# A change to a kernel

A Trainium2 kernel in raw Bass. Each change is traced through the code before it is run; then its result is given, and at the end why.

## The inputs

From the reference program:

~~~python
D_MODEL = 1024
BATCH = 1
SEQ = 512
DEPTH = 1
N_META = 16
BLOCK_Q = 128
EPS = 1e-6
NEG_INF = -1e30
SSM_WIDTH = D_MODEL // 2
SSM_GROUP = 16
SSM_GROUPS = SSM_WIDTH // SSM_GROUP
SSM_STATE = 64
DT_MIN = 1e-3
DT_MAX = 1e-1
ATT_HEADS = 4
QK_DIM = 64
V_DIM = 2 * QK_DIM
ATT_WIDTH = ATT_HEADS * V_DIM
QK_COLS = ATT_HEADS * 2 * QK_DIM
IN_COLS = SSM_WIDTH + 2 * QK_COLS + ATT_WIDTH + 2 * D_MODEL
SPLITS = (SSM_WIDTH,
          SSM_WIDTH + QK_COLS,
          SSM_WIDTH + 2 * QK_COLS,
          SSM_WIDTH + 2 * QK_COLS + ATT_WIDTH,
          SSM_WIDTH + 2 * QK_COLS + ATT_WIDTH + D_MODEL)
D_FF = ((8 * D_MODEL // 3 + 127) // 128) * 128
CONV_W = 3
DEPTH_2 = 2
GLA_HEADS = 4
GLA_DK = D_MODEL // 2 // GLA_HEADS
GLA_DV = D_MODEL // GLA_HEADS
GLA_GATE_RANK = 16
GLA_TAU = 16.0
GLA_CHUNK = 64
NSA_HEADS = 16
NSA_GROUPS = 4
NSA_HPG = NSA_HEADS // NSA_GROUPS
NSA_HEAD_DIM = D_MODEL // NSA_HEADS
CMP_BLOCK = 32
CMP_STRIDE = 16
CMP_HIDDEN = 256
SLC_BLOCK = 64
def setup_inputs(seed=0):
    out = dict(first_inputs(seed))
    for name, value in second_inputs(seed + 1).items():
        if name != "x":
            out[name + "_2"] = value
    return out
def setup_inputs(seed=0):
    import zlib
    import numpy as np
    out = dict(_drawn_inputs(seed))
    spreads = {}
    factors = {'ssm_a_re': 200.0,
     'ssm_glu_b': 8.0,
     'conv_b': 3.193,
     'gla_norm_g_2': 3.464,
     'nsa_cmp_pe_2': 3.792,
     'ssm_a_im': 10.739,
     'ssm_log_dt': 2.73,
     'ssm_b_re': 11.721,
     'ssm_b_im': 19.061,
     'ssm_c_re': 11.363,
     'ssm_c_im': 14.065}
    for name, (base, spread) in spreads.items():
        noise = np.random.default_rng([zlib.crc32(name.encode()), seed]).standard_normal(out[name].shape)
        drawn = base * np.exp(spread * noise) if base else spread * noise
        out[name] = __import__('jax').numpy.asarray(drawn.astype(out[name].dtype))
    for name, factor in factors.items():
        out[name] = (out[name] * factor).astype(out[name].dtype)
    return out
~~~

## The kernel

This version passes the check below. Parts that the changes do not touch are left out, as marked.

~~~python
from contextlib import ExitStack, contextmanager
import itertools
import math
import numpy as np
import concourse.bass as bass
from concourse import mybir
F32 = mybir.dt.float32
I32 = mybir.dt.int32
U32 = mybir.dt.uint32
F32R = mybir.dt.float32r
ALU = mybir.AluOpType
ACT = mybir.ActivationFunctionType
AX = mybir.AxisListType
P = 128
D = 1024
KD = D // P
# ... lines 17 to 19 left out
HALF = T1 // 2
TT = SEQ // P
EPS = 1e-6
LN_EPS = 1e-5
# ... lines 24 to 31 left out
GH = 4
NH = 16
NG = 4
NCMP = 31
NE = 16
# ... lines 37 to 43 left out
SPLITS = 5
# ... lines 45 to 98 left out
        at, out = 0, {}
# ... lines 100 to 108 left out
        self.eng, self.sem, self.n = eng, sem, 0
# ... lines 110 to 133 left out
    def send(self, sp):
        while self.sent < len(self.parts) and (self.sent < RING or self.sent - RING in self.free):
            n = self.sent
            if n == self.held:
                break
            if n >= RING and self.free[n - RING]:
                sp.wait_ge(*self.free[n - RING])
            for view, src in self.parts[n]:
                sp.dma_start(view(self.slot(n)), src() if callable(src) else src).then_inc(self.landed[n % RING], 16)
            self.sent += 1
    def arrived(self, pe, n):
        pe.wait_ge(self.landed[n % RING], self.target[n])
class Split:
    def __init__(self, W, nc, ws, slabs, sizes, hi_done, lo_done, read_by):
        self.W, self.nc, self.ws, self.slabs, self.sizes = W, nc, ws, slabs, sizes
        self.hi_done, self.lo_done, self.read_by, self.slots = hi_done, lo_done, read_by, ws.shape[1]
    def part(self, q, y):
        return self.ws[:, q % self.slots, y, 0:self.sizes[q]].bitcast(F32R)
    def hi(self, act, q):
        self.W.arrived(act, self.slabs[q])
        if q >= self.slots:
            act.wait_ge(*self.read_by[q - self.slots])
        self.nc.scalar.copy(self.part(q, 0), self.W.slot(self.slabs[q])[:, 0:self.sizes[q]]).then_inc(self.hi_done, 1)
    def lo(self, dve, q):
        dve.wait_ge(self.hi_done, q + 1)
        self.nc.vector.tensor_tensor(self.part(q, 1), self.W.slot(self.slabs[q])[:, 0:self.sizes[q]],
                                     self.ws[:, q % self.slots, 0, 0:self.sizes[q]], ALU.subtract).then_inc(self.lo_done, 1)
        self.W.retired_by(self.slabs[q], self.lo_done, q + 1)
    def both(self, pe, q, view):
        pe.wait_ge(self.lo_done, q + 1)
        return [view(self.part(q, y)) for y in range(2)]
# ... lines 165 to 179 left out
class Program:
    def __init__(self, nc, A, places1, places2, root):
        self.nc, self.A, self.p1, self.p2, self.root, self.stage_sems = nc, A, places1, places2, root, []
        self.ps = root.enter_context(nc.psum_tensor("ps", [P, 8, 512], F32))
        self.ring = self.sb(root, "ring", [P, RING, 2048])
        self.ident = self.sb(root, "ident", [P, P])
# ... lines 186 to 190 left out
        self.s5_y = nc.dram_tensor("s5_y", (4, P, C8, NB8), F32).ap()
# ... lines 192 to 198 stand in the diff
        self.W.held = self.n_moe[0][NGRP * EG][0]
# ... lines 200 to 207 left out
        self.W.free = {n: None for n in self.W.free}
    def sem(self, name):
        s = self.nc.alloc_semaphore(name=name)
        self.stage_sems.append(s)
        return s
    def sems(self, tag, *names):
        return [self.sem(f"{tag}_{x}") for x in names]
    def sb(self, ctx, name, shape, dt=F32):
        return ctx.enter_context(self.nc.sbuf_tensor(name, shape, dt))
    def const(self, which, name):
        a, b = (self.p1 if which == 1 else self.p2)[name]
        return self.A[f"const{which}"][:, a:b]
    def fm_slabs(self, w, c0, n, width=256):
        k = w.shape[0] // P
        return [self.W.add((slab_view(k, width), w[:, c0 + i * width:c0 + (i + 1) * width]
                            .rearrange("(k p) w -> p k w", p=P))) for i in range(n)]
    def tm_slabs(self, w, c0=0):
# ... lines 225 to 231 left out
        for it in range(len(units) + 2):
# ... lines 233 to 250 left out
    def weight_order(self):
# ... lines 252 to 266 left out
        self.n_gr = self.fm_slabs(w, 2064, 4)
# ... lines 268 to 275 stand in the diff
        self.n_no = self.tm_slabs(A["nsa_w_out_2"][0])
# ... lines 277 to 279 left out
        for bank, a, b in spans:
# ... lines 281 to 309 left out
    def tm_product(self, pe, slabs, lhsT, done, before=0, bank_free=None):
# ... lines 311 to 362 left out
    def norm_stage(self, tag, tiles, src, dst, dstT, kind, gam, bet, eps, loads=(), to_dram=None, dstT_lo=None):
        nc, ps, W = self.nc, self.ps, self.W
        with self.new_stage() as ctx:
# ... lines 366 to 368 left out
            st = self.lst if kind == "summed" else self.sb(ctx, tag + "_st", [P, 5, 8])
            epsb = self.lneps if kind == "summed" else self.sb(ctx, tag + "_eps", [P, 1])
            loaded, epsset, centred, rs, normed, turned, evac, lo_out, dve_own, act_own = self.sems(
                tag, "loaded", "epsset", "centred", "rs", "normed", "turned", "evac", "lo_out", "dve_own", "act_own")
            read = evac if dstT_lo is None else lo_out
# ... lines 374 to 376 left out
            @block.scalar
# ... lines 378 to 391 stand in the diff
                        link(nc.scalar.activation(junk[0:r], src[0:r, t, :], ACT.Square, **off,
                                                  accum_out=st[0:r, 0, t:t + 1]))
                    link(nc.scalar.activation(st[:, 1, 0:n], st[:, 0, 0:n], ACT.Ln, bias=epsb[:], scale=1 / D))
                    nc.scalar.activation(st[:, 2, 0:n], st[:, 1, 0:n], ACT.Exp, scale=-0.5).then_inc(rs, 1)
# ... lines 396 to 403 left out
            def _(dve):
# ... lines 405 to 425 left out
                    dve.wait_ge(centred, n)
# ... lines 427 to 434 stand in the diff
                        if i >= 2:
                            dve.wait_ge(turned, 2 * (i - 1))
# ... lines 437 to 444 stand in the diff
                        lo_part(i - 1)
# ... lines 446 to 471 left out
    def residual(self, link, t, new, centred, scale=ALPHA):
        st, y = self.lst, self.h[:, t, :].rearrange("p (a c) -> p a c", a=2)
        link(self.nc.vector.scalar_tensor_tensor(y, y, scale, new, ALU.mult, ALU.add, accum_out=st[:, 3, t:t + 1]))
        self.nc.vector.tensor_scalar(st[:, 4, t:t + 1], st[:, 3, t:t + 1], -1 / D, None, ALU.mult).then_inc(centred, 1)
    def squares(self, act, junk, centred):
        for t in range(TT):
            act.wait_ge(centred, t + 1)
            if t:
# ... lines 480 to 485 stand in the diff
            sb = self.sb
            ident = self.ident
# ... lines 488 to 555 left out
            KT = [(META, 0)] + [(P, META + P * t) for t in range(TT)]
# ... lines 557 to 1049 left out
    def attend_stage(self, m):
        nc, ps, W = self.nc, self.ps, self.W
        units = [(hd, i) for hd in range(H1) for i in range(TT + 1)]
        shape = [(META, META, 0)] + [(P, META + P * i, META + P * (i - 1)) for i in range(1, TT + 1)]
        KT = [(META, 0)] + [(P, META + P * t) for t in range(TT)]
# ... lines 1055 to 1224 left out
    def mix_stage(self, m):
        nc, ps, W, A, h = self.nc, self.ps, self.W, self.A, self.h
        with self.new_stage() as ctx:
# ... lines 1228 to 1243 left out
            KT = [(P, META + P * t, t) for t in range(TT)] + [(META, 0, TT)]
# ... lines 1245 to 1410 left out
        nc, ps, W, A, h = self.nc, self.ps, self.W, self.A, self.h
# ... lines 1412 to 1500 left out
        nc, ps, W, h = self.nc, self.ps, self.W, self.h
# ... lines 1502 to 1520 left out
        A, sb = self.A, self.sb
# ... lines 1522 to 1560 left out
    def gla_project(self, m):
        nc, ps, W, A, h = self.nc, self.ps, self.W, self.A, self.h
        with self.new_stage() as ctx:
# ... lines 1564 to 1793 left out
            def _(dve):
# ... lines 1795 to 1838 left out
                for it in range(N + 6):
# ... lines 1840 to 1873 left out
                    if hd is not None:
                        for a in range(2):
                            dve.wait_ge(oh_done, 2 * hd + a + 1)
# ... lines 1877 to 1886 stand in the diff
                    pool.dma_start(to, frm).then_inc(loaded, 16)
                pool.wait_ge(st_done, 2 * N)
                for to, frm in m["ln_loads"]:
                    pool.dma_start(to, frm).then_inc(self.ln_in, 16)
# ... lines 1891 to 1903 left out
    def moe_stage(self, tag, units, next_held, xT, yb, first, ln_loads):
        nc, ps, W, A, h = self.nc, self.ps, self.W, self.A, self.h
        with self.new_stage() as ctx:
# ... lines 1907 to 1971 left out
            def _(pe):
                for t in range(TT + 2):
                    if t < TT:
                        pe.wait_ge(normed, t + 1)
                        for k in range(KD):
# ... lines 1977 to 1979 left out
                            ins = nc.tensor.transpose(ps[:, b, P * (k % 4):P * (k % 4) + P], h[:, t, k * P:(k + 1) * P], self.ident[:])
                            if k % 4 == 3:
# ... lines 1982 to 1988 stand in the diff
# ... lines 1989 to 1996 left out
                    if u >= 0:
                        pe.wait_ge(part_out, u + 1)
# ... lines 1999 to 2019 stand in the diff
# ... lines 2020 to 2100 left out
            def _(act):
# ... lines 2102 to 2111 stand in the diff
                    W.arrived(act, slabs[q])
# ... lines 2113 to 2232 left out
            def _(dve):
# ... lines 2234 to 2259 left out
                def lo_x(blk, q):
# ... lines 2261 to 2274 stand in the diff
                    dve.wait_ge(rh_done, t + 1)
                    V.tensor_tensor(rl[:, t].bitcast(F32R).rearrange("p (k q) -> p k q", k=KD), h[:, t, :].rearrange("p (q k) -> p k q", k=KD),
                                    rh[:, t].rearrange("p (k q) -> p k q", k=KD), ALU.subtract).then_inc(rl_done, 1)
                rest_x(0)
                rest_x(1)
# ... lines 2280 to 2286 stand in the diff
                link(V.tensor_tensor(high[:], two[:, :, :, 0], two[:, :, :, 1], ALU.max))
# ... lines 2288 to 2292 left out
                link(V.reduce_max(gm[:, 1], by4(eq, TT), AX.X))
# ... lines 2294 to 2301 stand in the diff
                                     thr.rearrange("p (g a k) -> p g a k", g=NGRP, a=NGRP), ALU.is_gt))
                link(V.reduce_sum(extra[:], above[:].rearrange("p (g x) -> p g x", g=NGRP), AX.X))
# ... lines 2304 to 2309 left out
                link(V.reduce_sum(slotf[:], by4(over, TT), AX.X))
# ... lines 2311 to 2316 stand in the diff
                link(V.tensor_tensor(w[:], sel[:], s[:], ALU.mult))
                link(V.tensor_tensor(by4(w), by4(w), gsel[:, 0:16].unsqueeze(2).broadcast_to([P, 16, 4]), ALU.mult))
# ... lines 2319 to 2388 left out
                for t in range(TT):
                    V.scalar_tensor_tensor(h[:, t, :], h[:, t, :], ALPHA, rows[:, t, 0:D], ALU.mult, ALU.add).then_inc(h_out, 1)
                V.memset(lst[:], 0.0).then_inc(h_out, 1)
                dve.wait_ge(h_out, TT + 2)
                rest_y(1)
# ... lines 2394 to 2399 stand in the diff
                    sp.dma_start(to, frm).then_inc(loaded, 16)
# ... lines 2401 to 2406 left out
        A, sb = self.A, self.sb
# ... lines 2408 to 2436 left out
    def nsa(self, xT, gb, next_loads):
        sb = self.sb
        m = {"xT": xT, "gb": gb, "ln_loads": next_loads}
        with ExitStack() as at:
            m.update({"qT": sb(at, "nqT", [P, KD, SEQ]), "kd": sb(at, "nkd", [P, 2, NG, SEQ]),
                      "vsw": sb(at, "nvsw", [P, TT, 512]), "gates": sb(at, "ngates", [P, TT, 48]),
                      "kcT": sb(at, "nkcT", [P, NG, NCMP])})
            flat = xT[:].rearrange("p k c -> p (k c)")
            m["kpair"] = [[flat[:, 1024 * (2 * kv + 1 - q):] for q in range(2)] for kv in range(2)]
            with ExitStack() as cc:
                m.update({"o": sb(cc, "no_o", [P, TT, D]), "xh": sb(cc, "nxh", [P, KD, SEQ]), "xl": sb(cc, "nxl", [P, KD, SEQ])})
                self.norm_stage("l1", TILES2, self.h, self.h, m["xh"], "summed", gb[:, 0], gb[:, 1], LN_EPS, dstT_lo=m["xl"])
# ... lines 2449 to 2454 stand in the diff
    def nsa_project(self, m):
        nc, ps, W, A = self.nc, self.ps, self.W, self.A
        with self.new_stage() as ctx:
# ... lines 2458 to 2466 left out
            loaded, pr_done, raw_out, sw_done, rope_done, kc_out, dup, paired, own, cosd, g_done, g_out, g_turned, v_done, v_out, hi_done, lo_done = \
                self.sems("np", "loaded", "pr_done", "raw_out", "sw_done", "rope_done", "kc_out", "dup", "paired", "own", "cos_done",
                          "g_done", "g_out", "g_turned", "v_done", "v_out", "hi_done", "lo_done")
            loads = [(cos, self.const(2, "cos")), (sin, self.const(2, "sin")), (swap[:], self.const(2, "swap"))]
            loads += [(pe_[64 * g:64 * g + 64, :], A["nsa_cmp_pe_2"].rearrange("o t d -> d (o t)")) for g in range(2)]
# ... lines 2472 to 2481 stand in the diff
            def _(pe):
                for it in range(NT + 1):
                    if it < NT:
                        kind, n, i, what = tiles[it]
# ... lines 2486 to 2494 left out
                    if u >= 0 and tiles[u][0] == "rope":
# ... lines 2496 to 2577 left out
                        V.tensor_tensor(m["qT"][:, what[1], :], t2[:, 0], t2[:, 1], ALU.add).then_inc(rope_done, 1)
# ... lines 2579 to 2588 left out
            def _(pool):
                for to, frm in loads:
# ... lines 2591 to 2597 stand in the diff
                        for gp in range(2):
                            for e in range(2):
                                for u in range(2):
# ... lines 2601 to 2609 stand in the diff
                sp.wait_ge(dup, 16 * 8)
                sp.wait_ge(paired, 16 * 32)
    def nsa_compress(self, m):
        nc, ps, W, A = self.nc, self.ps, self.W, self.A
        with self.new_stage() as ctx:
# ... lines 2615 to 2624 left out
            swap = sb(ctx, "cm_swap", [P, P])
# ... lines 2626 to 2631 stand in the diff
                     (cs[:, 0:NCMP], self.const(2, "coscmp")), (cs[:, NCMP:2 * NCMP], self.const(2, "sincmp")),
# ... lines 2633 to 2672 left out
            @block.scalar
# ... lines 2674 to 2679 stand in the diff
                nc.scalar.copy(h1[:].rearrange("p k (g n) -> p (k g) n", g=NG),
                               ps[:, 2, 0:256].rearrange("p (k n) -> p k n", n=32)[:, :, 0:NCMP]).then_inc(h1_out, 1)
# ... lines 2682 to 2692 left out
            def _(pool):
                nc.gpsimd.memset(h1v[:], 0.0).then_inc(zeroed, 1)
                nc.gpsimd.memset(m["vc"][:], 0.0).then_inc(zeroed, 1)
            @block.vector
# ... lines 2697 to 2702 stand in the diff
# ... lines 2703 to 2716 left out
                link(V.tensor_tensor(m["kcT"][:], by4(ps[:, 6, 0:C4]), table(1), ALU.mult))
                link(V.tensor_tensor(m["kcT"][:], m["kcT"][:], t1[:], ALU.add))
# ... lines 2719 to 2721 left out
    def nsa_attention(self, m):
        nc, ps, W = self.nc, self.ps, self.W
        with self.new_stage() as ctx:
            sb = self.sb
            qT, kd, vsw, gates, vc, pcT, kcT = m["qT"], m["kd"], m["vsw"], m["gates"], m["vc"], m["pcT"], m["kcT"]
# ... lines 2727 to 2748 stand in the diff
            self.n_ln += 1
            block = ctx.enter_context(nc.Block())
            def banks_free(pe):
                def free(t):
# ... lines 2753 to 2755 left out
                    elif t == 2:
                        pe.wait_ge(t_out, 2 * N)
                    elif t == 3:
                        pe.wait_ge(lo_out, KD)
# ... lines 2760 to 2778 stand in the diff
                        i = units[n][2]
                        for e in range(2):
                            pe.wait_ge(scaled, 2 * n + e + 1)
                            if n:
                                pe.wait_ge(t_out, 2 * n + e - 1)
# ... lines 2784 to 2795 stand in the diff
                        u, j, i = units[n]
                        bank = 6 + u % 2
                        if n % PAIR == 0 and u >= 2:
                            pe.wait_ge(lo_out, u - 1)
                        pe.wait_ge(t_out, 2 * n + 2)
                        c = 256 * j + 64 * (u // 2)
                        for b in range(i + 1):
                            for e in range(2):
# ... lines 2804 to 2837 stand in the diff
                        nk = P * (units[n][2] + 1)
                        if n >= 2:
# ... lines 2840 to 2846 stand in the diff
                        act.wait_ge(maxed, it + 1)
# ... lines 2848 to 2864 stand in the diff
# ... lines 2865 to 2870 left out
# ... lines 2871 to 2883 stand in the diff
                        s, nk = it % 2, P * (i + 1)
                        dve.wait_ge(s_done, it + 1)
                        V.tensor_reduce(st[:, it % 4, 0:2], ps[:, 2 * s:2 * s + 2, 0:nk], AX.X, ALU.max, negate=True)\
                            .then_inc(maxed, 1)
                    n = it - 1
                    if 0 <= n < N:
                        u, j, i = units[n]
                        q, nk = st[:, n % 4], P * (i + 1)
                        dve.wait_ge(exped, 2 * n + 2)
                        link(V.reciprocal(q[:, 4:6], q[:, 2:4]))
                        link(V.tensor_tensor(q[:, 6:8], q[:, 4:6],
                                             gates[:, i, 6 * u:6 * u + 6].rearrange("p (e c) -> p c e", c=3)[:, 1 + j], ALU.mult))
# ... lines 2896 to 2928 stand in the diff
# ... lines 2929 to 2931 left out
# ... lines 2932 to 2937 stand in the diff
                    nc.gpsimd.memset(pc[i], 0.0).then_inc(c_zeroed, 1)
                pool.wait_ge(pv_done, N)
# ... lines 2940 to 2975 left out
~~~

## The check

Each version is built for the chip and then run in the instruction-level simulator with its race detector on. The run must end, and the outputs must be finite and agree with the reference within bounds. A version can fail by a data race, a semaphore race, a deadlock, NaN or inf, wrong values, a read of memory that it has not written, or a refusal by the build. The simulator fills memory that was never written with NaN and refuses most reads of bytes that still belong to an earlier tile.

## Change 1, to the kernel above

~~~diff
--- before.py
+++ after.py
@@ -192,7 +192,7 @@
         self.y_slots = nc.dram_tensor("y_slots", (NB * P, D), F32).ap()
         self.W = Weights(self.ring, self.sems("slab_landed", *range(RING)), self.sem("slab_used"))
         self.out_stored = self.sem("out_stored")
-        self.ln_in, self.squared, self.n_ln = self.sem("ln_in"), self.sem("ln_squared"), 0
+        self.ln_in, self.squared, self.rooted, self.n_ln = self.sem("ln_in"), self.sem("ln_squared"), self.sem("ln_rooted"), 0
         self.stage_sems = []
         self.group = [None] * NX
         self.weight_order()
@@ -268,8 +268,8 @@
         self.n_go = self.tm_slabs(A["gla_w_out_2"][0])
         self.n_moe = [self.moe_slabs(0)]
         w = A["nsa_w_in_2"][0]
+        self.n_nkv = [self.fm_slabs(w, c, 1)[0] for c in (1024, 1280, 1536, 2048)]
         self.n_nq = self.fm_slabs(w, 0, 4)
-        self.n_nkv = [self.fm_slabs(w, c, 1)[0] for c in (1024, 1280, 1536, 2048)]
         self.n_gate = self.fm_slabs(w, 2560, 1, 48)[0]
         self.n_nv = [self.fm_slabs(w, c, 1)[0] for c in (1792, 2304)]
         self.n_cmp = [self.cmp_slabs(A["nsa_w_cmp_k1_2"][0]), self.cmp_slabs(A["nsa_w_cmp_v1_2"][0])]
@@ -378,14 +378,12 @@
             def _(act):
                 for to, frm in loads:
                     act.dma_start(to, frm).then_inc(loaded, 16)
-                if kind == "summed":
-                    act.wait_ge(self.squared, TT * self.n_ln)
-                elif kind:
+                if kind in ("rms", "ln"):
                     act.preload_act_table_set("natural_log_exp_and_others")
                     act.wait_ge(epsset, 2)
-                if kind:
+                if kind in ("rms", "ln"):
                     link = Chain(act, act_own)
-                    for i, (r, t, c0) in enumerate(tiles if kind != "summed" else ()):
+                    for i, (r, t, c0) in enumerate(tiles):
                         if kind == "ln":
                             act.wait_ge(centred, i + 1)
                         off = {"bias": st[0:r, 4, t:t + 1]} if kind == "ln" else {}
@@ -427,8 +425,9 @@
                 if loads:
                     dve.wait_ge(loaded, 16 * len(loads))
                 if kind == "summed":
-                    dve.wait_ge(self.ln_in, 32 * self.n_ln)
-                dve.wait_ge(rs, 1)
+                    dve.wait_ge(self.rooted, 2 * self.n_ln)
+                else:
+                    dve.wait_ge(rs, 1)
                 for i, (r, t, c0) in enumerate(tiles):
                     x = src[0:r, t, :]
                     if kind == "rms":
@@ -437,8 +436,9 @@
                         nc.vector.scalar_tensor_tensor(y[0:r, i % 2, :], x, st[0:r, 2, t:t + 1], gam[0:r, :],
                                                        ALU.mult, ALU.mult).then_inc(normed, 1)
                     else:
-                        link(nc.vector.scalar_tensor_tensor(dst[0:r, t, :], x, st[0:r, 4, t:t + 1], gam[0:r, :],
-                                                            ALU.add, ALU.mult))
+                        if kind == "ln" or t >= 2:
+                            link(nc.vector.scalar_tensor_tensor(dst[0:r, t, :], x, st[0:r, 4, t:t + 1], gam[0:r, :],
+                                                                ALU.add, ALU.mult))
                         nc.vector.scalar_tensor_tensor(dst[0:r, t, :], dst[0:r, t, :], st[0:r, 2, t:t + 1], bet[0:r, :],
                                                        ALU.mult, ALU.add).then_inc(normed, 1)
                     if dstT_lo is not None and i:
@@ -480,6 +480,18 @@
                 act.wait_ge(self.squared, TT * (self.n_ln - 1) + t)
             self.nc.scalar.activation(junk, self.h[:, t, :], ACT.Square, bias=self.lst[:, 4, t:t + 1],
                                       accum_out=self.lst[:, 0, t:t + 1]).then_inc(self.squared, 1)
+        act.wait_ge(self.squared, TT * self.n_ln)
+        self.nc.scalar.activation(self.lst[:, 1], self.lst[:, 0], ACT.Ln, bias=self.lneps[:], scale=1 / D).then_inc(self.rooted, 1)
+        act.wait_ge(self.rooted, 2 * self.n_ln - 1)
+        self.nc.scalar.activation(self.lst[:, 2], self.lst[:, 1], ACT.Exp, scale=-0.5).then_inc(self.rooted, 1)
+    def centre(self, dve, link, gam, t):
+        x = self.h[:, t, :]
+        link(self.nc.vector.scalar_tensor_tensor(x, x, self.lst[:, 4, t:t + 1], gam, ALU.add, ALU.mult))
+    def centre_first(self, dve, link, gam):
+        dve.wait_ge(self.ln_in, 32 * self.n_ln)
+        for t in range(2):
+            dve.wait_ge(self.squared, TT * (self.n_ln - 1) + t + 1)
+            self.centre(dve, link, gam, t)
     def front_stage(self, m):
         nc, ps, W, A, h = self.nc, self.ps, self.W, self.A, self.h
         with self.new_stage() as ctx:
@@ -1877,10 +1889,12 @@
                             V.tensor_tensor(ol[:, 2 * hd + a].bitcast(F32R), oT[:, 2 * hd + a], oh[:, GH * a + hd], ALU.subtract).then_inc(ol_done, 1)
                 for q in range(15, 17):
                     S.lo(dve, q)
+                link(V.memset(self.lneps[:], LN_EPS))
                 link(V.memset(self.lst[:], 0.0))
                 for t in range(TT):
                     dve.wait_ge(y_done, t + 1)
                     self.residual(link, t, ps[:, ybank[t]:ybank[t] + 2, :], centred)
+                self.centre_first(dve, link, m["gb"][:, 0])
             @block.gpsimd
             def _(pool):
                 for to, frm in loads:
@@ -1982,7 +1996,7 @@
                                 ins.then_inc(turned, 1)
                     if t == 1:
                         pe.wait_ge(loaded, 16 * len(loads))
-                        pe.wait_ge(ones_set, 4)
+                        pe.wait_ge(ones_set, 3)
                     u = t - 1
                     if 0 <= u < TT:
                         pe.wait_ge(evac, 2 * u + 2)
@@ -1999,21 +2013,28 @@
                         ins = nc.tensor.matmul(ps[:, 4, NE * u:NE * (u + 1)], part4[:, u % 2], pick, start=True, stop=True)
                 ins.then_inc(lg_done, 1)
                 pe.wait_ge(g_done, 1)
-                pe.wait_ge(ones_set, 2)
+                pe.wait_ge(ones_set, 1)
                 nc.tensor.matmul(ps[:, 5, 0:20], before, gsel[:], start=True, stop=False)
                 for d in range(1, TT + 1):
                     ins = nc.tensor.matmul(ps[:, 5, 4 * d:20], ones[:], gsel[:, 0:20 - 4 * d], start=False, stop=(d == TT))
                 ins.then_inc(cum_done, 1)
+                def gathered(k, a):
+                    for t in range(TT):
+                        ins = nc.tensor.matmul(ps[:, xbank[k], 256 * a:256 * a + 256], (rh, rl)[a][:, t, k * P:(k + 1) * P].bitcast(F32R),
+                                               onehot[:, t].bitcast(F32R), start=(t == 0), stop=(t == TT - 1))
+                    if a:
+                        ins.then_inc(xp_done, 1)
+                pe.wait_ge(rh_done, TT)
+                pe.wait_ge(hot, TT)
+                for k in range(6):
+                    gathered(k, 0)
                 pe.wait_ge(rl_done, TT)
-                pe.wait_ge(hot, TT)
-                for k in range(KD):
-                    if k >= 6:
-                        pe.wait_ge(xp_out, k - 3)
+                for k in range(6):
+                    gathered(k, 1)
+                for k in range(6, KD):
+                    pe.wait_ge(xp_out, k - 3)
                     for a in range(2):
-                        for t in range(TT):
-                            ins = nc.tensor.matmul(ps[:, xbank[k], 256 * a:256 * a + 256], (rh, rl)[a][:, t, k * P:(k + 1) * P].bitcast(F32R),
-                                                   onehot[:, t].bitcast(F32R), start=(t == 0), stop=(t == TT - 1))
-                    ins.then_inc(xp_done, 1)
+                        gathered(k, a)
                 def turn_x(blk, q):
                     if q == 0:
                         pe.wait_ge(x_in[blk % 2], 32 * (blk // 2))
@@ -2102,10 +2123,6 @@
                 link = Chain(act, aown)
                 if first:
                     act.wait_ge(self.zeros_in, 16 * NB)
-                act.wait_ge(ones_set, 1)
-                act.wait_ge(squared, TT * n_ln)
-                link(nc.scalar.activation(lst[:, 1], lst[:, 0], ACT.Ln, bias=self.lneps[:], scale=1 / D))
-                nc.scalar.activation(lst[:, 2], lst[:, 1], ACT.Exp, scale=-0.5).then_inc(rs, 1)
                 def hi(q):
                     if q >= NQ:
                         return
@@ -2261,14 +2278,13 @@
                     dve.wait_ge(xt_hi, 2 * (blk - 2) + q + 1)
                     o, x0 = (xbT[:, blk % 2, y, 4 * q:4 * q + 4, :].rearrange("p k c -> p (k c)") for y in (1, 0))
                     V.tensor_tensor(o.bitcast(F32R), ps[:, 7, :], x0, ALU.subtract).then_inc(xt_lo, 1)
-                V.memset(self.lneps[:], LN_EPS).then_inc(ones_set, 1)
                 V.memset(ones[:], 1.0).then_inc(ones_set, 1)
                 V.memset(gsel[:], 0.0).then_inc(ones_set, 1)
                 V.memset(wr[:, :, NE:32], 0.0).then_inc(ones_set, 1)
-                dve.wait_ge(ln_in, 32 * n_ln)
-                dve.wait_ge(rs, 1)
+                dve.wait_ge(self.rooted, 2 * n_ln)
                 for t in range(TT):
-                    link(V.scalar_tensor_tensor(h[:, t, :], h[:, t, :], lst[:, 4, t:t + 1], yb[:, 0], ALU.add, ALU.mult))
+                    if t >= 2:
+                        self.centre(dve, link, yb[:, 0], t)
                     V.scalar_tensor_tensor(h[:, t, :], h[:, t, :], lst[:, 2, t:t + 1], yb[:, 1], ALU.mult, ALU.add).then_inc(normed, 1)
                 dve.wait_ge(normed, TT)
                 def rest_x(t):
@@ -2280,7 +2296,7 @@
                 lo(0)
                 dve.wait_ge(loaded, 16 * len(loads))
                 dve.wait_ge(s_out, 1)
-                dve.wait_ge(ones_set, 4)
+                dve.wait_ge(ones_set, 3)
                 link(V.tensor_tensor(by4(biased, TT), by4(s, TT), br[:].unsqueeze(1).broadcast_to([P, TT, NE]), ALU.add))
                 two = biased[:].rearrange("p (g a b) -> p g a b", a=2, b=2)
                 link(V.tensor_tensor(top[:, :, 0:2], two[:, :, :, 0], two[:, :, :, 1], ALU.add))
@@ -2294,8 +2310,6 @@
                 V.tensor_tensor(gsel[:, 0:16].rearrange("p (t g) -> p t g", t=TT), by4(eq, TT),
                                 gm[:, 1].unsqueeze(2).broadcast_to([P, TT, NGRP]), ALU.is_ge).then_inc(g_done, 1)
                 dve.wait_ge(g_done, 1)
-                rest_x(2)
-                rest_x(3)
                 dve.wait_ge(cum_done, 1)
                 link(V.tensor_tensor(above[:].rearrange("p (g a k) -> p g a k", g=NGRP, a=NGRP),
                                      ps[:, 5, 16:20].unsqueeze(1).unsqueeze(3).broadcast_to([P, NGRP, NGRP, NX]),
@@ -2311,6 +2325,8 @@
                 for t in range(TT):
                     V.tensor_scalar(onehot[:, t].bitcast(F32R), slots, slotf[:, t:t + 1], None, ALU.is_equal).then_inc(hot, 1)
                 V.tensor_copy(slot[:], slotf[:]).then_inc(slot_done, 1)
+                rest_x(2)
+                rest_x(3)
                 lo(1)
                 lo(2)
                 rank(by4(sel), by4(biased), 16, 2.0)
@@ -2394,6 +2410,7 @@
                 for t in range(TT):
                     dve.wait_ge(back_done, t + 1)
                     self.residual(link, t, ps[:, back[t]:back[t] + 2, :], centred, 1.0)
+                self.centre_first(dve, link, yb[:, 0])
             @block.sync
             def _(sp):
                 for to, frm in loads:
@@ -2449,6 +2466,8 @@
                 self.nsa_project(m)
             m["vc"] = sb(at, "nvc", [P, NG, 256])
             m["pcT"] = sb(at, "npcT", [P, TT, NG, P])
+            m["cb"], m["ib"] = (sb(at, "n" + n, [P, P], mybir.dt.bfloat16) for n in ("cb", "ib"))
+            m["cmask"] = sb(at, "ncmask", [P, TT, NCMP])
             self.nsa_compress(m)
             self.recycle_semaphores()
             self.nsa_attention(m)
@@ -2472,10 +2491,10 @@
             rope = [(self.n_nq[i // 2], i % 2, ("q", i)) for i in range(8)]
             flat = [(self.n_nkv[j], i, (j, i)) for j in range(2) for i in range(2)]
             rope2 = [(self.n_nkv[2 + j], i, ("k", j, i)) for j in range(2) for i in range(2)]
-            tiles = [("rope", *x) for x in rope] + [("flat", *x) for x in flat] + [("rope", *x) for x in rope2]
+            tiles = [("flat", *x) for x in flat] + [("rope", *x) for x in rope2] + [("rope", *x) for x in rope]
             NT = len(tiles)
             nrope = [sum(t[0] == "rope" for t in tiles[:i]) for i in range(NT + 1)]
-            S = Split(W, nc, ws, self.n_nq + self.n_nkv + [self.n_gate] + self.n_nv, [2048] * 8 + [KD * 48] + [2048] * 2,
+            S = Split(W, nc, ws, self.n_nkv + self.n_nq + [self.n_gate] + self.n_nv, [2048] * 8 + [KD * 48] + [2048] * 2,
                       hi_done, lo_done, [(pr_done, 2 * i + 2) for i in range(8)] + [(g_done, 1)])
             block = ctx.enter_context(nc.Block())
             @block.tensor
@@ -2591,7 +2610,6 @@
                     pool.dma_start(to, frm).then_inc(loaded, 16)
             @block.sync
             def _(sp):
-                W.send(sp)
                 for kv in range(2):
                     sp.wait_ge(kc_out, 2 * kv + 2)
                     for half in range(2):
@@ -2601,9 +2619,10 @@
                                     to = m["kpair"][kv][half][64 * e:64 * e + 64, 0:1024].rearrange("p (t g n) -> p g t n", t=8, g=NG)
                                     sp.dma_start(to[:, 2 * u + gp], kc[64 * gp:64 * gp + 64, kv, half, u, e, :]
                                                  .rearrange("p (t n) -> p t n", t=8)).then_inc(paired, 16)
+                W.send(sp)
                 for j in range(2):
                     for i in range(2):
-                        sp.wait_ge(rope_done, 8 + 2 * j + i + 1)
+                        sp.wait_ge(rope_done, 2 * j + i + 1)
                         for g in range(2):
                             a, b = slice(64 * g, 64 * g + 64), slice(64 - 64 * g, 128 - 64 * g)
                             sp.dma_start(kd[b, j, 2 * i + g, :], kd[a, j, 2 * i + g, :]).then_inc(dup, 16)
@@ -2626,6 +2645,11 @@
             loaded, h_done, h_out, turned, h1_out, rep_done, k_done, k_out, sw_done, v_done, v_out, zeroed, own = self.sems(
                 "cm", "loaded", "h_done", "h_out", "turned", "h1_out", "rep_done", "k_done", "k_out", "sw_done", "v_done", "v_out",
                 "zeroed", "own")
+            causal = sb(ctx, "cm_causal", [P, P])
+            anyb = sb(ctx, "cm_any", [P, TT])
+            t_loaded = self.sem("cm_t_loaded")
+            tables = [(causal[:], self.const(2, "causal")), (m["cmask"][:], self.const(2, "cmpmask").rearrange("p (t n) -> p t n", t=TT)),
+                      (anyb[:], self.const(2, "cmpany"))]
             w2 = A["nsa_w_cmp_k2_2"][0].rearrange("(k p) d -> p k d", p=P)
             loads = [(w2k[:, :, 0:64], w2), (w2k[:, :, 64:128], w2),
                      (w2v[:], A["nsa_w_cmp_v2_2"][0].rearrange("(k p) d -> p k d", p=P)),
@@ -2674,6 +2698,8 @@
             def _(act):
                 for to, frm in loads:
                     act.dma_start(to, frm).then_inc(loaded, 16)
+                for to, frm in tables:
+                    act.dma_start(to, frm).then_inc(t_loaded, 16)
                 act.wait_ge(h_done, 1)
                 nc.scalar.activation(hs[:, 0], ps[:, 0, 0:256], ACT.Silu).then_inc(h_out, 1)
                 act.wait_ge(turned, 1)
@@ -2697,6 +2723,11 @@
             def _(dve):
                 link = Chain(dve, own)
                 V = nc.vector
+                V.tensor_copy(m["ib"][:], self.ident[:])
+                dve.wait_ge(t_loaded, 16 * len(tables))
+                V.tensor_copy(m["cb"][:], causal[:])
+                g4 = m["gates"][:].rearrange("p t (h c) -> p t h c", c=3)
+                link(V.tensor_tensor(g4[:, :, :, 0], g4[:, :, :, 0], anyb[:].unsqueeze(2).broadcast_to([P, TT, NH]), ALU.mult))
                 dve.wait_ge(loaded, 16 * len(loads))
                 dve.wait_ge(zeroed, 2)
                 dve.wait_ge(turned, 2)
@@ -2727,22 +2758,19 @@
             pc = [x.rearrange("p (h n) -> p h n", n=32) for y in (m["xT"][:, 6:8].rearrange("p a c -> p (a c)"), self.h[:, TT, :])
                   for x in (y[:, 0:512], y[:, 512:1024])]
             cst = sb(ctx, "na_cst", [P, TT, 3, NH])
-            cmask = sb(ctx, "na_cmask", [P, TT, NCMP])
-            anyb = sb(ctx, "na_any", [P, TT])
-            loads = [(cmask[:], self.const(2, "cmpmask").rearrange("p (t n) -> p t n", t=TT)), (anyb[:], self.const(2, "cmpany"))]
             p = m["xT"][:, 0:6].rearrange("p (s e) c -> p s e c", e=2)
             pT = m["gb"][:].rearrange("p s (e c) -> p s e c", e=2)
             oh, ol = (sb(ctx, "na_" + n, [P, KD, SEQ]) for n in ("oh", "ol"))
             ws = sb(ctx, "na_ws", [P, 2, 2, 2048])
             st = sb(ctx, "na_st", [P, 4, 8])
-            causal = sb(ctx, "na_causal", [P, P])
-            cb, ib = (sb(ctx, "na_" + n, [P, P], mybir.dt.bfloat16) for n in ("cb", "ib"))
-            loaded, masked, s_done, maxed, exped, scaled, t_done, t_out, pv_done, o_done, hi_out, lo_out, \
+            cb, ib, cmask = m["cb"], m["ib"], m["cmask"]
+            s_done, maxed, exped, scaled, t_done, t_out, pv_done, o_done, hi_out, lo_out, \
                 hi_done, lo_done, w_read, y_done, centred, own = self.sems(
-                    "na", "loaded", "masked", "s_done", "maxed", "exped", "scaled", "t_done", "t_out",
+                    "na", "s_done", "maxed", "exped", "scaled", "t_done", "t_out",
                     "pv_done", "o_done", "hi_out", "lo_out", "hi_done", "lo_done", "w_read", "y_done", "centred", "own")
-            c_loaded, c_zeroed, c_even, c_scored, c_read, c_shifted, c_exped, c_scaled, c_turned, c_out = self.sems(
-                "nc", "loaded", "zeroed", "even", "scored", "read", "shifted", "exped", "scaled", "turned", "out")
+            c_zeroed, c_read, c_shifted, c_exped, c_scaled = self.sems("nc", "zeroed", "read", "shifted", "exped", "scaled")
+            CT = (2, 3, 6, 7)
+            product_of = {16 if u == 0 else 8 * u + 12: u for u in range(NH // 2)}
             units = [(u, j, i) for u in range(NH // 2) for j in range(2) for i in (3, 2, 1, 0)]
             N, PAIR = len(units), 8
             S = Split(W, nc, ws, self.n_no, [2048] * 4, hi_done, lo_done, [(w_read, q + 1) for q in range(4)])
@@ -2760,19 +2788,27 @@
                 return free
             @block.tensor
             def _(pe):
-                pe.wait_ge(masked, 2)
                 for it in range(N + 5):
                     if it < N:
                         u, j, i = units[it]
                         nk = P * (i + 1)
                         if it >= 2:
                             pe.wait_ge(exped, 2 * (it - 1))
+                            if it - 2 in CT:
+                                pe.wait_ge(c_read, CT.index(it - 2) + 1)
                         for e in range(2):
                             r = slice(64 * e, 64 * e + 64)
                             nc.tensor.matmul(ps[:, 2 * (it % 2) + e, 0:nk], qT[r, u, P * i:P * (i + 1)],
                                              kd[r, j, u // 2, 0:nk], start=True, stop=False)
                         for e in range(2):
                             ins = nc.tensor.matmul(ps[:, 2 * (it % 2) + e, P * i:nk], ib[:], cb[:], start=False, stop=True)
+                        if it in CT:
+                            c = CT.index(it)
+                            for v in range(NH // 2):
+                                for e in range(2):
+                                    r = slice(64 * e, 64 * e + 64)
+                                    ins = nc.tensor.matmul(ps[:, 2 * (it % 2) + e, 256 + 32 * v:256 + 32 * v + NCMP],
+                                                           qT[r, v, P * c:P * (c + 1)], kcT[r, v // 2, :], start=True, stop=True)
                         ins.then_inc(s_done, 1)
                     n = it - 3
                     if 0 <= n < N:
@@ -2784,12 +2820,17 @@
                             for b in range(i + 1):
                                 ins = nc.tensor.transpose(ps[:, 4 + e, P * b:P * (b + 1)], p[:, n % 3, e, P * b:P * (b + 1)],
                                                           self.ident[:])
+                            if n - 4 in CT:
+                                c = CT.index(n - 4)
+                                pe.wait_ge(c_scaled, c + 1)
+                                for g in (2 * e, 2 * e + 1):
+                                    ins = nc.tensor.transpose(ps[:, 4 + e, 256 + P * (g % 2):256 + P * (g % 2) + P],
+                                                              pc[c][:, 4 * g:4 * g + 4, :].rearrange("p h n -> p (h n)"), self.ident[:])
                             ins.then_inc(t_done, 1)
                     n = it - 4
-                    if n == PAIR:
-                        pe.wait_ge(c_out, TT)
-                    if n > 0 and n % PAIR == 0:
-                        u = n // PAIR - 1
+                    if it in product_of:
+                        u = product_of[it]
+                        pe.wait_ge(t_out, 2 * (CT[-1] + 4) + 2)
                         nc.tensor.matmul(ps[:, 6 + u % 2, :], vc[:, u // 2, P * (u % 2):P * (u % 2) + P], pcT[:, :, u // 2, :],
                                          start=False, stop=True).then_inc(o_done, 1)
                     if 0 <= n < N:
@@ -2804,34 +2845,9 @@
                                 ins = nc.tensor.matmul(ps[64 * e:64 * e + 64, bank, P * i:P * (i + 1)], vsw[:, b, c:c + 64],
                                                        pT[:, n % 2, e, P * b:P * (b + 1)], start=(n % PAIR == 0 and b == 0), stop=False)
                         ins.then_inc(pv_done, 1)
-                    if it < 2 * TT:
-                        i, e = divmod(it, 2)
-                        if e:
-                            pe.wait_ge(c_even, i + 1)
-                        elif i:
-                            pe.wait_ge(c_read, i)
-                        r = slice(64 * e, 64 * e + 64)
-                        for u in range(NH // 2):
-                            ins = nc.tensor.matmul(ps[:, 7, 256 * e + 32 * u:256 * e + 32 * u + NCMP], qT[r, u, P * i:P * (i + 1)],
-                                                   kcT[r, u // 2, :], start=True, stop=True)
-                        ins.then_inc(c_scored if e else c_even, 1)
-                    elif it < 3 * TT:
-                        i = it - 2 * TT
-                        pe.wait_ge(c_scaled, i + 1)
-                        if i:
-                            pe.wait_ge(c_out, i)
-                        else:
-                            pe.wait_ge(c_read, TT)
-                        for g in range(NG):
-                            ins = nc.tensor.transpose(ps[:, 7, P * g:P * (g + 1)], pc[i][:, 4 * g:4 * g + 4, :].rearrange("p h n -> p (h n)"),
-                                                      self.ident[:])
-                        ins.then_inc(c_turned, 1)
                 self.tm_product3(pe, S, 0, 4, (oh, ol), w_read, y_done, banks_free(pe))
             @block.scalar
             def _(act):
-                for to, frm in loads:
-                    act.dma_start(to, frm).then_inc(c_loaded, 16)
-                act.dma_start(causal[:], self.const(2, "causal")).then_inc(loaded, 16)
                 for it in range(N + 7):
                     n = it - 3
                     if 0 <= n < N:
@@ -2840,7 +2856,11 @@
                             act.wait_ge(pv_done, n - 1)
                         for e in range(2):
                             act.wait_ge(t_done, 2 * n + e + 1)
-                            nc.scalar.copy(pT[:, n % 2, e, 0:nk], ps[:, 4 + e, 0:nk]).then_inc(t_out, 1)
+                            ins = nc.scalar.copy(pT[:, n % 2, e, 0:nk], ps[:, 4 + e, 0:nk])
+                            if n - 4 in CT:
+                                ins = nc.scalar.copy(pcT[:, CT.index(n - 4), 2 * e:2 * e + 2, :].rearrange("p g q -> p (g q)"),
+                                                     ps[:, 4 + e, 256:512])
+                            ins.then_inc(t_out, 1)
                     if it < N:
                         i, s = units[it][2], it % 2
                         nk = P * (i + 1)
@@ -2848,17 +2868,12 @@
                         for e in range(2):
                             nc.scalar.activation(p[:, it % 3, e, 0:nk], ps[:, 2 * s + e, 0:nk], ACT.Exp, bias=st[:, it % 4, e:e + 1],
                                                  accum_out=st[:, it % 4, 2 + e:3 + e]).then_inc(exped, 1)
-                    if it >= 2 and it % 2 == 0 and it < 2 + 2 * TT:
-                        i = it // 2 - 1
-                        act.wait_ge(c_shifted, i + 1)
-                        nc.scalar.activation(pc[i][:, :, 0:NCMP], pc[i][:, :, 0:NCMP], ACT.Exp).then_inc(c_exped, 1)
-                    if 2 * TT <= it < 3 * TT:
-                        i = it - 2 * TT
-                        act.wait_ge(c_turned, i + 1)
-                        nc.scalar.copy(pcT[:, i].rearrange("p g q -> p (g q)"), ps[:, 7, :]).then_inc(c_out, 1)
-                    n = it - 6
-                    if n >= 0 and n % PAIR == PAIR - 1:
-                        u = n // PAIR
+                    if it - 1 in CT:
+                        c = CT.index(it - 1)
+                        act.wait_ge(c_shifted, c + 1)
+                        nc.scalar.activation(pc[c][:, :, 0:NCMP], pc[c][:, :, 0:NCMP], ACT.Exp).then_inc(c_exped, 1)
+                    if it - 1 in product_of:
+                        u = product_of[it - 1]
                         act.wait_ge(o_done, u + 1)
                         nc.scalar.copy(oh[:, u].bitcast(F32R), ps[:, 6 + u % 2, :]).then_inc(hi_out, 1)
                     if it in (20, 36):
@@ -2871,13 +2886,8 @@
             def _(dve):
                 link = Chain(dve, own)
                 V = nc.vector
-                V.tensor_copy(ib[:], self.ident[:]).then_inc(masked, 1)
-                dve.wait_ge(loaded, 16)
-                V.tensor_copy(cb[:], causal[:]).then_inc(masked, 1)
                 link(V.memset(self.lst[:], 0.0))
-                dve.wait_ge(c_loaded, 16 * len(loads))
                 g4 = gates[:].rearrange("p t (h c) -> p t h c", c=3)
-                link(V.tensor_tensor(g4[:, :, :, 0], g4[:, :, :, 0], anyb[:].unsqueeze(2).broadcast_to([P, TT, NH]), ALU.mult))
                 for it in range(N + 8):
                     if it < N:
                         i = units[it][2]
@@ -2896,33 +2906,31 @@
                         for e in range(2):
                             x = p[:, n % 3, e, 0:nk]
                             V.tensor_scalar(x, x, q[:, 6 + e:7 + e], None, ALU.mult).then_inc(scaled, 1)
-                    if it % 2 and it < 2 * TT:
-                        i = it // 2
-                        x = pc[i][:, :, 0:NCMP]
-                        dve.wait_ge(c_zeroed, i + 1)
-                        dve.wait_ge(c_scored, i + 1)
+                    if it in CT:
+                        c = CT.index(it)
+                        x = pc[c][:, :, 0:NCMP]
+                        dve.wait_ge(c_zeroed, c + 1)
                         for e in range(2):
-                            src = ps[:, 7, 256 * e:256 * e + 256].rearrange("p (h n) -> p h n", n=32)
+                            src = ps[:, 2 * (it % 2) + e, 256:512].rearrange("p (h n) -> p h n", n=32)
                             ins = V.tensor_tensor(x.rearrange("p (h a) n -> p a h n", a=2)[:, e], src[:, :, 0:NCMP],
-                                                  cmask[:, i, :].unsqueeze(1).broadcast_to([P, NH // 2, NCMP]), ALU.add)
+                                                  cmask[:, c, :].unsqueeze(1).broadcast_to([P, NH // 2, NCMP]), ALU.add)
                             if e:
                                 ins.then_inc(c_read, 1)
                             else:
                                 link(ins)
-                        dve.wait_ge(c_read, i + 1)
-                        link(V.tensor_reduce(cst[:, i, 0], x, AX.X, ALU.max))
-                        V.tensor_tensor(x, x, cst[:, i, 0].unsqueeze(2).broadcast_to([P, NH, NCMP]), ALU.subtract).then_inc(c_shifted, 1)
-                    if it >= 3 and it % 2 and it < 3 + 2 * TT:
-                        i = it // 2 - 1
+                        dve.wait_ge(c_read, c + 1)
+                        link(V.tensor_reduce(cst[:, c, 0], x, AX.X, ALU.max))
+                        V.tensor_tensor(x, x, cst[:, c, 0].unsqueeze(2).broadcast_to([P, NH, NCMP]), ALU.subtract).then_inc(c_shifted, 1)
+                    if it - 2 in CT:
+                        i = CT.index(it - 2)
                         x = pc[i][:, :, 0:NCMP]
                         dve.wait_ge(c_exped, i + 1)
                         link(V.reduce_sum(cst[:, i, 1], x, AX.X))
                         link(V.reciprocal(cst[:, i, 1], cst[:, i, 1]))
                         link(V.tensor_tensor(cst[:, i, 2], cst[:, i, 1], g4[:, i, :, 0], ALU.mult))
                         V.tensor_tensor(x, x, cst[:, i, 2].unsqueeze(2).broadcast_to([P, NH, NCMP]), ALU.mult).then_inc(c_scaled, 1)
-                    n = it - 7
-                    if n >= 0 and n % PAIR == PAIR - 1:
-                        u = n // PAIR
+                    if it - 2 in product_of:
+                        u = product_of[it - 2]
                         dve.wait_ge(hi_out, u + 1)
                         V.tensor_tensor(ol[:, u].bitcast(F32R), ps[:, 6 + u % 2, :], oh[:, u], ALU.subtract).then_inc(lo_out, 1)
                     if it in (22, 38):
@@ -2932,6 +2940,7 @@
                 for t in range(TT):
                     dve.wait_ge(y_done, t + 1)
                     self.residual(link, t, ps[:, 2 * t:2 * t + 2, :], centred)
+                self.centre_first(dve, link, m["gb"][:, 0])
             @block.gpsimd
             def _(pool):
                 for i in range(TT):
~~~

### Trace

1. The hunks, in order.
- Init: adds persistent semaphore `rooted`, allocated before `self.stage_sems = []`.
- `weight_order`: `n_nkv` slabs go before `n_nq`.
- `norm_stage`: "summed" loses its ACT work, waits on `rooted`, and skips centring for t<2.
- `squares`: adds Ln and Exp into `lst[:,1]` and `lst[:,2]`. New helpers are `centre` and `centre_first`.
- GLA: sets `lneps` and calls `centre_first`.
- MoE: `ones_set` thresholds fall by one, the gather matmuls are split by half, `rest_x(2)` and `rest_x(3)` move, and `centre_first` closes the DVE program.
- `nsa`: `cb`, `ib` and `cmask` are held across stages.
- `nsa_project`: tile order, Split order and SP order change.
- `nsa_compress`: loads the tables and scales the gates.
- `nsa_attention`: compressed scores go to columns 256:512 of banks 0-3, their transposes to banks 4-5, and products follow `product_of`.

2. `rooted`. Each `squares` call adds two. Ln waits `squared >= TT*n_ln`, and Exp waits `2*n_ln-1`. For n_ln=1 these are 4 and 1, and consumers wait for 2. Is `lneps` written before Ln? The GLA memset precedes the residuals, which raise `centred`, on which the squares wait.

3. `centre_first`. It waits `ln_in >= 32*n_ln`, then `squared >= 4*(n_ln-1)+t+1`. Tile 0 is therefore overwritten only after ACT has read it for Square. In attention `pT` shares storage with `gb`, but Pool waits `pv_done >= N` there, and the `ln_in` wait precedes the gamma read. The later beta read is on the same DVE stream, which already met that wait. For `l1`, `dst` is `self.h`, so a skipped centring reads centred data. The final norm's call is left out, as is GLA's binding of `gb`.

4. MoE counts. Three memsets now feed `ones_set`: ones=1, gsel=2, wr=3. The waits 1 and 3 match, and `g_done` covers gsel. The gather runs six banks for a=0 and then for a=1, with `xp_done` raised only at a=1, still in k order. Could starting columns 256:512 spoil columns 0:256? `start` clears bits and not data, and the a=0 group has finished. `hot >= TT` follows DVE's reads of bank 5. Beyond what `hot` needs, `rl_done` needs only `rh_done`, so no cycle is printed.

5. Projection. Slab i is read by tiles 2i and 2i+1 in the new order, and `read_by` is `pr_done >= 2i+2`: slab 0 needs 2, slab 7 needs 16. Flat tiles are the first four and give `kc_out` 2 and 4. Key ropes are the first four, so waits 1..4 are right. SP waits for `kc_out` before `W.send`; this needs the first slabs resident from the previous stage. The RING value is left out, but the sender runs RING slabs ahead of known retirements, and those needed before `kc_out` reaches 4 are 0 to 3. Nothing printed makes this hang.

6. Compress. `t_loaded` reaches 48 before `cb` and the gates are changed. `cb` and `ib` are bf16 copies in SBUF, legal for DVE. The gate multiply happens once, because its old site is removed. Space barely grows.

7. Attention scores. CT=(2,3,6,7) has i=1,0,1,0, so nk=256,128,256,128. Compressed writes occupy 256+32v, with v=7 ending at 510. For each v, row tile e=0 goes to bank 2s and e=1 to bank 2s+1, so no bank receives both row tiles. Reuse: it=4 waits `exped >= 6` and `c_read >= 1`; it=9 waits `c_read >= 4`. PE against the readers is closed.

8. Pipeline. DVE scales c=0 at it=4 after ACT's `c_exped` at it=3. PE transposes at n=6 (it=9), into 256:512 beside nk=256. The last case, n=11, runs at it=14. `t_out >= 24` precedes the product at it=16. Product 7 is at it=68, inside N+5=69; ACT reads at 69 and DVE at 70, inside 71 and 72. Unit 2's first PV at it=20 waits `lo_out >= 1`, produced at DVE it=18. No deadlock.

9. Can ACT and DVE meet in one score bank? At it=2, s=0, DVE does `V.tensor_reduce(...).then_inc(maxed, 1)`. That releases ACT at `act.wait_ge(maxed, it + 1)` to read `ps[:, 2 * s + e, 0:nk]` with Exp, in banks 0 and 1. DVE then handles n=1, whose wait `exped >= 4` covers only the Exps of units 0 and 1. It next reaches `if it in CT`, whose only cross-engine wait is `c_zeroed`, and reads `ps[:, 2 * (it % 2) + e, 256:512]`: banks 0 and 1 again, all four quadrants.

10. A closing wait would have to show `exped >= 5` or 6 before those reads. The first such DVE wait is at it=3 (n=2, `exped >= 6`), after them. In the other direction, ACT waits for `c_shifted` only at it=3, after Exp(2). Nothing orders the two reads. The same holds at it=3 for banks 2 and 3, and at 6 and 7. Disjoint columns do not help: the Trainium skill's PSUM page says ScalarE-read with VectorE-read on one bank × quadrant collides, even at disjoint columns. The old code kept these scores in bank 7, away from the Exps, and other printed two-engine readers are chained, as with `hi_out` before `ol`.

11. Weighing. Counts, ring reuse, and product and transpose indices close. The exposed place is the unordered ACT and DVE reading of banks 0-3 at CT units. No bytes are wrong in a plain memory model, so the failure depends on bank conflicts between two readers being checked. The forecast is a bank conflict, first at unit 2, with considerable doubt.

Verdict before the run: it fails with a data race (chance of passing: 52 in 100).

### Result

The version failed with a data race.

~~~text
PsumBankConflict: PSUM bank conflict (core 0): DVE READ(ps) and the earlier Activation READ(ps) both use PSUM bank 0, partitions 0-31, and nothing orders them: the earlier instruction is Activation instruction #712 and engine DVE is only synchronized with Activation instructions through #711.
Prior Instruction I-16355 : ACT Activation wait:S[na_maxed]>=3 out=[dt.float32@xT_set+2048:[[4096, 128], [1, 256]], dt.float32@na_st_set+18:[[32, 128], [1, 1]]] in=[dt.float32@ps_set:[[4096, 128], [1, 256]], dt.float32@na_st_set+16:[[32, 128], [1, 1]], 1, 0] func=ActivationFunctionType.Exp  update:S[na_exped]++1
Current Instruction I-16941 : DVE TensorTensor wait:S[nc_zeroed]>=1 out=[dt.float32@xT_set+3072:[[4096, 128], [64, 8], [1, 31]]] in=[dt.float32@ps_set+256:[[4096, 128], [32, 8], [1, 31]], dt.float32@ncmask_set:[[124, 128], [0, 8], [1, 31]]] op=AluOpType.add  update:S[na_own]++1
~~~

## Trying a fix

Steps 9 and 10 found it: Activation #712 is unit 2's Exp in bank 0 (`na_maxed>=3`); the DVE add at column 256 waits only `nc_zeroed>=1`, known through #711. One wait for both Exps, before that add, also covers units 3, 6 and 7.

~~~diff
--- before.py
+++ after.py
@@ -2911,4 +2911,5 @@
                         x = pc[c][:, :, 0:NCMP]
                         dve.wait_ge(c_zeroed, c + 1)
+                        dve.wait_ge(exped, 2 * it + 2)
                         for e in range(2):
                             src = ps[:, 2 * (it % 2) + e, 256:512].rearrange("p (h n) -> p h n", n=32)
~~~

The Exps of unit `it` bring `exped` to `2 * it + 2`, so both finish before DVE reads either bank. They need `maxed >= it + 1`, raised earlier in the same DVE iteration; ACT's preceding copies at unit 7 need transposes of unit 4, scaled at DVE iteration 5, and ACT waits for `c_shifted` one iteration later. No cycle follows and no space is taken. A hidden fault later in attention or in wrong values remains the main risk. Chance of passing: 83 in 100.

The patched version passed the check.

The pass confirms that waiting for both Exps before the compressed reads closes the reported conflict, at all four CT units, without a deadlock in the simulator; the patched version was not run on a chip. It cures the fault and keeps the change. It gives up one harmless overlap: the `e=0` read of bank `2 * (it % 2)` now waits also for the Exp in the other bank.

## Why change 1 failed

The deciding rule is in the message and in the Trainium skill's PSUM page: ScalarE and VectorE must not read one bank and quadrant at once, even at disjoint columns. That page measured error 1004 and mostly wrong data for overlapping readers, so on a chip the run can report that error and read wrong data whenever the two reads overlap. Before the change the compressed scores lay in bank 7, which the Exps did not read, and ACT's copy from it waited for `c_turned`.

The trace in hindsight. The forecast was right, although its chance of passing was 52. Steps 9 and 10 decided it and hold. Step 5 leaned on the unprinted RING value. Step 3 left GLA's binding of `gb` and the final norm's call open. Step 11's doubt whether two readers of a bank are checked is settled by the message. The pass of the patched version, which keeps the rest of the change, answers the open points of steps 3 and 5 for the simulator. No second fault showed.

To carry over. When new data is packed into spare columns of a PSUM bank that another engine already uses, check that semaphore waits order every two accesses by different engines to the same 32-partition quadrant of that bank, two reads included. Look especially at a read placed after the increment that releases the other reader.
